# A change to a kernel

A Trainium2 kernel in Tile for eight cores. Each change is traced through the code before it is run; then its result is given, and at the end why.

## The inputs

From the reference program:

~~~python
D_MODEL = 1024
BATCH = 1
SEQ = 256
DEPTH = 2
GRID_W = 64
CTX_LEN = 256
N_MOD = 9
RET_HEADS = 4
RET_DK = 256
RET_DV = 512
RET_CHUNK = 128
ATT_HEADS = 8
ATT_KV_HEADS = 2
ATT_HD = 128
Q_BLOCK = 128
FFN_DIM = 2816
ROPE_THETA = 10000.0
EPS = 1e-6
N_RET = (DEPTH + 1) // 2
N_ATT = DEPTH // 2
ADA_SCALE = 0.5
kernel_name = "hybrid_retention_gqa_macaron_dit"
F32 = jnp.float32
_drawn_inputs = setup_float32
def setup_float32(seed: int = 0) -> dict:
    key = jax.random.key(0)
    ks = jax.random.split(key, 20)
    D = D_MODEL
    nrm = lambda k, shp, fan: jax.random.normal(k, shp, F32) * fan ** -0.5
    ret_in = RET_HEADS * (2 * RET_DK + 2 * RET_DV)
    att_in = (ATT_HEADS + 2 * ATT_KV_HEADS) * ATT_HD
    base = jnp.log(-jnp.log1p(-(2.0 ** (-5.0 - jnp.arange(RET_HEADS, dtype=F32)))))
    return {
        "x": jax.random.normal(ks[0], (BATCH, SEQ, D), F32),
        "c": jax.random.normal(ks[1], (BATCH, D), F32),
        "ctx": jax.random.normal(ks[2], (BATCH, CTX_LEN, D), F32),
        "c_ctx": jax.random.normal(ks[3], (D,), F32),
        "ada_w": nrm(ks[4], (DEPTH, D, N_MOD * D), D) * ADA_SCALE,
        "ada_b": 0.01 * jax.random.normal(ks[5], (DEPTH, N_MOD * D), F32),
        "norm_g": 1.0 + 0.02 * jax.random.normal(ks[6], (DEPTH, 3, D), F32),
        "ffn_w1": nrm(ks[7], (DEPTH, 2, D, 2 * FFN_DIM), D),
        "ffn_w2": nrm(ks[8], (DEPTH, 2, FFN_DIM, D), FFN_DIM),
        "ret_w_in": nrm(ks[9], (N_RET, D, ret_in), D),
        "ret_w_out": nrm(ks[10], (N_RET, RET_HEADS * RET_DV, D), RET_HEADS * RET_DV),
        "ret_decay_f": base[None] + 0.01 * jax.random.normal(ks[11], (N_RET, RET_HEADS), F32),
        "ret_decay_b": base[None] + 0.01 * jax.random.normal(ks[12], (N_RET, RET_HEADS), F32),
        "att_w_qkv": nrm(ks[13], (N_ATT, D, att_in), D),
        "att_w_o": nrm(ks[14], (N_ATT, ATT_HEADS * ATT_HD, D), ATT_HEADS * ATT_HD),
        "att_q_gain": 1.0 + 0.02 * jax.random.normal(ks[15], (N_ATT, ATT_HD), F32),
        "att_k_gain": 1.0 + 0.02 * jax.random.normal(ks[16], (N_ATT, ATT_HD), F32),
        "final_g": 1.0 + 0.02 * jax.random.normal(ks[17], (D,), F32),
    }
def setup_float32(seed=0):
    import zlib
    import numpy as np
    out = dict(_drawn_inputs(seed))
    spreads = {}
    factors = {'ada_b': 4.237, 'norm_g': 5.705, 'att_q_gain': 8.0, 'att_k_gain': 8.0, 'final_g': 2.869}
    for name, (base, spread) in spreads.items():
        noise = np.random.default_rng([zlib.crc32(name.encode()), seed]).standard_normal(out[name].shape)
        drawn = base * np.exp(spread * noise) if base else spread * noise
        out[name] = __import__('jax').numpy.asarray(drawn.astype(out[name].dtype))
    for name, factor in factors.items():
        out[name] = (out[name] * factor).astype(out[name].dtype)
    return out
def setup_inputs():
    return {k: jnp.asarray(v).astype(jnp.bfloat16) for k, v in setup_float32(0).items()}
~~~

## The kernel

This version passes the check below. Parts that the changes do not touch are left out, as marked.

~~~python
import numpy as np
import concourse.bass as bass
from concourse import mybir
BF = mybir.dt.bfloat16
F16 = mybir.dt.float16
F32 = mybir.dt.float32
ALU = mybir.AluOpType
AF = mybir.ActivationFunctionType
ALL = ("core_a", "core_b", "hbm")
T = 256
EPS = 1e-6
HSC = 2.0 ** -5
OSC = 2.0 ** -8
def input_shard_spec():
    return {
        "x": (None, None, ALL),
        "ctx": (None, None, ALL),
        "c": (None, ALL),
        "c_ctx": (ALL,),
        "ada_w": (None, ALL, None),
        "norm_g": (None, None, ALL),
        "final_g": (ALL,),
# ... lines 23 to 45 left out
class Order:
    def __init__(self):
        self.now, self.gens, self.flags = 0.0, [], {}
    def spawn(self, gen, prio, ready=None, flag=None):
        self.gens.append([self.now if ready is None else ready, prio, gen, flag, False])
    def set_prio(self, prio):
        self.cur[1] = prio
    def up(self, name):
        return name in self.flags and self.flags[name] <= self.now
    def raise_flag(self, name, after=0.0):
        self.flags[name] = self.now + after
    def run(self):
        while self.gens:
            best = None
            for g in self.gens:
                t = g[0]
                if g[3] is not None:
                    if g[3] not in self.flags:
                        continue
                    t = max(t, self.flags[g[3]])
                key = (max(t, self.now), g[1] - 100 * g[4])
                if best is None or key < best[0]:
                    best = (key, g)
            assert best is not None, [(g[1], g[3]) for g in self.gens]
            (t, _), g = best
            self.now = t
            self.cur = g
            try:
                r = next(g[2])
            except StopIteration:
                self.gens.remove(g)
                continue
            self.now += r[0]
            g[0] = self.now + r[1]
            g[3] = r[2] if len(r) > 2 else None
            g[4] = len(r) > 3
def kernel(tc, ins, outs):
    nc = tc.nc
    with tc.manual_schedule():
        _kernel(tc, nc, ins, outs[0])
def _kernel(tc, nc, ins, out):
    V, S, G, PE, SP = nc.vector, nc.scalar, nc.gpsimd, nc.tensor, nc.sync
# ... lines 88 to 97 left out
    GRP = [list(range(8))]
    MM = 0.125
    with tc.sbuf_pool(name="w", bufs=1) as wp, tc.sbuf_pool(name="st", bufs=1) as st, \
            tc.sbuf_pool(name="tmp", bufs=2) as tp, \
            tc.psum_pool(name="ps", bufs=6) as pp, tc.psum_pool(name="pt", bufs=2) as pq:
        def psum(w=512, dt=F32):
            return pp.tile([128, w], dt, name="ps", tag="ps")
        def psmall(w, dt=F32):
            return pq.tile([128, w], dt, name="pt", tag="pt")
        NR = 29
        rows = st.tile([64, 128], BF, name="rows")
        V.memset(rows[0:2, :], 0.0)
        xin = [st.tile([128, 2, 128], BF, name=f"xin{s}") for s in range(2)]
        ids = st.tile([128, 256], F16, name="ids")
        dec = st.tile([128, 2], BF, name="dec")
        pm = st.tile([128, 8], F32, name="pm")
        ident, rotm = ids[:, 0:128], ids[:, 128:256]
        ada = [wp.tile([128, 9 * 1024], BF, name=f"ada{l}") for l in range(2)]
        w1 = [[None, None], [None, None]]
        w2 = [[None, None], [None, None]]
        for l, f in ((0, 0), (0, 1), (1, 0)):
            w1[l][f] = wp.tile([128, 8, 704], BF, name=f"w1_{l}{f}")
            w2[l][f] = wp.tile([128, 3, 1024], BF, name=f"w2_{l}{f}")
        wri = wp.tile([128, 8, 1024], BF, name="wri")
        wro = wp.tile([128, 2, 1024], BF, name="wro")
        cs = st.tile([128, 2, 256], F16, name="cs")
        ccol = st.tile([128, 2], BF, name="ccol")
        dtab = st.tile([128, 3, 512], BF, name="dtab")
        zero1 = st.tile([128, 1], F32, name="zero1")
        V.memset(zero1[:], 0.0)
        dum = st.tile([128, 1], F32, name="dum")
# ... lines 129 to 141 left out
        S.dma_start(out=dec[:, 1:2], in_=ins["ret_decay_b"][:, :].to_broadcast([128, 1]))
        S.dma_start(out=dtab[:, 2, :], in_=d_dm[:, :])
        SP.dma_start(out=rows[26:27, :], in_=ins["final_g"][:].unsqueeze(0))
        SP.dma_start(out=rows[27:28, :], in_=ins["att_q_gain"][:, :])
        SP.dma_start(out=rows[28:29, :], in_=ins["att_k_gain"][:, :])
        pend = []
        def load(dst, src, depth=2, after=None):
            i = SP.dma_start(out=dst, in_=src)
            if after is not None or len(pend) >= depth:
                tc.add_manual_dep(i.ins, after.ins.name if after is not None else pend[-depth], mybir.DependencyInfo(
                    mybir.DependencyClass.Sync, mybir.DependencyReason.DATA), reason="pace the weight loads")
            pend.append(i.ins.name)
        def load_w1(l, f, gs=(0, 1), khs=(0, 1), after=None):
            v = ins["ffn_w1"][l, f, :, :].rearrange("(k p) (g n) -> p k g n", p=128, g=2)
            for g in gs:
                for kh in khs:
                    load(w1[l][f][:, 4 * kh:4 * kh + 4, 352 * g:352 * g + 352],
                         v[:, 4 * kh:4 * kh + 4, g, bass.ds(pid * 352, 352)],
                         after=after)
        def load_w2(l, f, after=None):
            v = ins["ffn_w2"][l, f, :, :]
            load(w2[l][f][:, 0:2, :], v[0:256, :].rearrange("(k p) n -> p k n", p=128), after=after)
            load(w2[l][f][0:96, 2, :], v[256:352, :])
        def load_ret():
            v = ins["ret_w_in"][0, :, :].rearrange("(k p) n -> p k n", p=128)
            hd = pid // 2
            load(wri[:, :, 256:512], v[:, :, bass.ds(hd * 256 + 1024, 256)])
            load(wri[:, :, 0:256], v[:, :, bass.ds(hd * 256, 256)])
            load(wri[:, :, 512:768], v[:, :, bass.ds(pid * 256 + 2048, 256)])
            load(wri[:, :, 768:1024], v[:, :, bass.ds(pid * 256 + 4096, 256)])
            load(cs[:], d_ret[:, :, :])
        load_w1(0, 0, gs=(0,), khs=(0,))
        def load_ada(l, j0, j1):
            for j in range(j0, j1):
                load(ada[l][:, 1024 * j:1024 * j + 1024], ins["ada_w"][l, :, 1024 * j:1024 * j + 1024])
        def early_loads(after):
            load_w2(0, 0, after=after)
            load_ada(0, 3, 9)
            load_ret()
            load(pm[:], d_pid[bass.ds(pid, 1), :, :].rearrange("o p f -> (o p) f"))
            load(wro[:], ins["ret_w_out"][0, :, :].rearrange("(k p) n -> p k n", p=128))
            load_w1(0, 1)
            load_w2(0, 1)
            load_ada(1, 0, 9)
            load_w1(1, 0)
            load_w2(1, 0)
        lt = wp.tile([128, 8192], BF, name="wri2", tag="wri")
        wqk = lt[:, 0:3072].rearrange("p (k n) -> p k n", k=8)
        wao = lt[:, 3072:4096]
        csa = st.tile([128, 2, 256], F32, name="csa", tag="csa")
        lt = wp.tile([128, 9 * 1024], BF, name="late", tag="ada0")
        w1[1][1] = lt[:, 0:5632].rearrange("p (k n) -> p k n", k=8)
        w2[1][1] = lt[:, 5632:8704].rearrange("p (k n) -> p k n", k=3)
        def late_loads():
            v = ins["att_w_qkv"][0, :, :].rearrange("(k p) n -> p k n", p=128)
            kv = pid // 4
            load(wqk[:, :, 128:256], v[:, :, bass.ds(kv * 128 + 1024, 128)])
            load(wqk[:, :, 256:384], v[:, :, bass.ds(kv * 128 + 1280, 128)])
            load(wqk[:, :, 0:128], v[:, :, bass.ds(pid * 128, 128)])
            load(wao, ins["att_w_o"][0, :, :])
            load(csa[:], d_att[:, :, :])
            load_w1(1, 1)
            load_w2(1, 1)
        H = [st.tile([128, 8, T + 1], F16, name=f"H{s}") for s in range(2)]
        R = [st.tile([128, 8, T], F16, name=f"R{s}") for s in range(2)]
        FO = R[1]
        NSUM = 14
        SU = [st.tile([128, 8, 2], F32, name=f"SU{i}") for i in range(NSUM)]
        MJ = [(0, 0, 3), (0, 3, 9), (1, 0, 9)]
        RM = [st.tile([128, 8, 2 * (j1 - j0)], F32, name=f"RM{i}") for i, (l, j0, j1) in enumerate(MJ)]
        nsum = [0]
        od = Order()
        ones_b = st.tile([128, 1], BF, name="ones_b")
        V.memset(ones_b[:], 1.0)
        cols = st.tile([128, NR], F32, name="cols")
        identb = st.tile([128, 128], BF, name="identb")
        sc4 = st.tile([128, 4], BF, name="sc4")
        scf = st.tile([128, 2], F32, name="scf")
# ... lines 220 to 223 left out
        X = [st.tile([128, T], F32, name=f"X{s}") for s in range(2)]
        mod = st.tile([128, 18, 2], F32, name="mod")
        gsc = st.tile([128, 6, 2], F32, name="gsc")
        gat = st.tile([128, 6, 2], F32, name="gat")
        gw = st.tile([128, 6], F32, name="gw")
        V.memset(gw[:], 0.5)
        V.memset(gw[:, 1:5:3], 1.0)
        with tc.collective(replica_groups=GRP, shared_outs=[t[:] for t in H + R + SU + RM], sems=44) as cc:
            sems = list(cc.sems)
            def gather(dst, src):
                sem = sems.pop(0)
                inc = cc.remote_dma_broadcast_einops(dst, src, remote_sem=sem, repeat="R p f -> S p R f")
                cc.wait_inc(sem, inc, acquire=[dst])
            def alltoall(dst, src):
                sem = sems.pop(0)
                inc = cc.remote_dma_broadcast_einops(dst, src, remote_sem=sem, rearrange="R p S f -> S p R f")
                cc.wait_inc(sem, inc, acquire=[dst])
            def modulation(i):
                l, j0, j1 = MJ[i]
                n = j1 - j0
                p = psmall(32 * n)
                for j in range(j0, j1):
                    for r in range(8):
                        o = (j - j0) * 8 + r
                        PE.matmul(p[:, 4 * o:4 * o + 4], lhsT=ada[l][:, 1024 * j + 128 * r:1024 * j + 128 * r + 128],
                                  rhs=sc4[:], start=True, stop=True)
                    if i:
                        yield (0.5, 0.0)
                lo = tp.tile([128, 8 * n, 2], F32, name="mlo", tag="mlo", bufs=1)
                src = tp.tile([128, 8, 2 * n], F32, name="msrc", tag=f"msrc{i}", bufs=1)
                pv = p[:].rearrange("p (o q) -> p o q", q=4)
                V.tensor_copy(lo[:], pv[:, :, 2:4])
                w = V.tensor_tensor(src[:].rearrange("p r (j s) -> p r j s", s=2),
                                pv[:, :, 0:2].rearrange("p (j r) s -> p r j s", r=8),
                                lo[:].rearrange("p (j r) s -> p r j s", r=8), op=ALU.add)
                alltoall(RM[i][:], src[:])
                if i == 0:
                    load_w1(0, 0, gs=(0,), khs=(1,), after=w)
                    load_w1(0, 0, gs=(1,))
                yield (0.0, 2.0)
                mj = mod[:, 9 * l + j0:9 * l + j1, :]
                V.tensor_reduce(mj, RM[i][:].rearrange("p r (j s) -> p j s r", s=2), axis=mybir.AxisListType.X, op=ALU.add)
                V.tensor_tensor(mj, mj, cols[:, 2 + 9 * l + j0:2 + 9 * l + j1].unsqueeze(2).to_broadcast([128, n, 2]),
                                op=ALU.add)
                sets = {0: ((0, 1),), 1: ((1, 3),), 2: ((3, 6),)}[i]
                for k, e in sets:
                    V.scalar_tensor_tensor(gsc[:, k:e, :], mod[:, 3 * k + 1:3 * e:3, :], 1.0,
                                           cols[:, 20 + k:20 + e].unsqueeze(2).to_broadcast([128, e - k, 2]),
                                           op0=ALU.add, op1=ALU.mult)
                    V.tensor_tensor(gat[:, k:e, :], mod[:, 3 * k + 2:3 * e:3, :],
                                    gw[:, k:e].unsqueeze(2).to_broadcast([128, e - k, 2]), op=ALU.mult)
                od.raise_flag(f"mod{i}")
            nhalf = st.tile([128, 2], F32, name="nhalf")
            V.memset(nhalf[:], -0.5)
            epst = {}
            def eps_tile(v):
                if v not in epst:
                    epst[v] = st.tile([128, 1], F32, name=f"eps{len(epst)}")
                    V.memset(epst[v][:], v)
                return epst[v][:]
            for e in (EPS * HSC * HSC / 8, EPS * OSC * OSC / 2, EPS):
                eps_tile(e)
            def rsqrt(v, name, dt=F16):
                r = st.tile([128, 2], dt, name=name)
                G.tensor_tensor(r[:], v, nhalf[:], op=ALU.pow)
                return r
            def bcast_tok(r, n, name):
                pb = psmall(128 * n)
                for b in range(n):
                    PE.matmul(pb[:, 128 * b:128 * b + 128], lhsT=r[:, b:b + 1].to_broadcast([128, 128]),
                              rhs=ident, start=True, stop=True)
                rb = tp.tile([128, 128 * n], F32, name=name, tag="rb%d" % n, bufs=4)
                S.activation(rb[:], pb[:], AF.Copy)
                return rb
            def send_sums(sq_list, scale, eps):
# ... lines 299 to 305 left out
                own = st.tile([128, 2], F32, name=f"own{i}")
# ... lines 307 to 312 left out
            def token_total(i, masked=False):
                tot = st.tile([128, 2], F32, name=f"tot{i}")
                src = SU[i][:].rearrange("p r b -> p b r")
                if masked:
                    sel = st.tile([128, 2, 8], F32, name=f"sel{i}")
                    V.tensor_tensor(sel[:], src, pm[:].unsqueeze(1).to_broadcast([128, 2, 8]), op=ALU.mult)
                    src = sel[:]
                V.tensor_reduce(tot[:], src, axis=mybir.AxisListType.X, op=ALU.add)
                return tot
            def norm(s, n):
                src = tp.tile([128, T + 1], F16, name="hsrc", tag="hsrc%d" % s)
                if n:
                    S.activation(src[:, 0:T], X[s][:], AF.Copy, scale=gsc[:, n, s:s + 1])
                else:
                    w = V.tensor_scalar(src[:, 0:T], X[s][:], gsc[:, n, s:s + 1], None, op0=ALU.mult)
                    if s == 0:
                        early_loads(w)
                i = 9 * (n // 3) + 3 * (n % 3)
                V.tensor_copy(src[:, T:T + 1], mod[:, i, s:s + 1])
                gather(H[s][:], src[:])
                key = f"rbc{s}{n}"
                res[key] = []
                if n:
                    sq = tp.tile([128, T], BF, name="xsq", tag="xsq")
                    S.activation(sq[:], X[s][:], AF.Square)
                    od.spawn(close(key, sq, None), -100, ready=od.now + 2.5)
                    yield (0.0, 5.0)
                else:
                    od.spawn(close(key, None, first_sums[s]), -100, ready=od.now + 2.0)
                    yield (0.0, 3.5)
                return key
            res = {}
            def close(key, sq, i):
                if sq is not None:
                    i = norm_sums(sq)
                    yield (0.1, 2.4)
                tot = token_total(i)
                r = rsqrt(tot[:], f"r{i}")
                yield (0.0, 1.1)
                res[key] += [r, bcast_tok(r, 2, "rbc")]
                od.raise_flag(key, 0.4)
            first_sums = {}
            def norm_sums(sq):
                return send_sums([sq[:]], HSC * HSC / 1024.0, EPS * HSC * HSC / 8)
            def reduce_add(s, n, pe=False):
                g = gat[:, n, s:s + 1]
                if pe:
                    p = psum(T)
                    for k in range(8):
                        PE.matmul(p[:], lhsT=ident, rhs=R[s][:, k, :], start=(k == 0), stop=(k == 7))
                    V.scalar_tensor_tensor(X[s][:], p[:], g, X[s][:], op0=ALU.mult, op1=ALU.add)
                    return
                a = tp.tile([128, 4, T], F16, name="ra", tag="ra", bufs=1)
                b = tp.tile([128, 2, T], F16, name="rb_", tag="rb_", bufs=1)
                V.tensor_tensor(a[:], R[s][:, 0:4, :], R[s][:, 4:8, :], op=ALU.add)
                V.tensor_tensor(b[:], a[:, 0:2, :], a[:, 2:4, :], op=ALU.add)
                for h in range(2):
                    V.scalar_tensor_tensor(X[s][:], b[:, h, :], g, X[s][:], op0=ALU.mult, op1=ALU.add)
            def project_out(s, lhs, rhs, scale=None):
                n = len(lhs)
                src = tp.tile([128, 8, T], F16, name="ysrc", tag="ysrc", bufs=1)
                ps = []
                for q in range(4):
                    p = psum(512)
                    ps.append(p)
                    for a in range(n - 1):
                        PE.matmul(p[:, 0:T], lhsT=lhs[a](2 * q), rhs=rhs[a], start=(a == 0), stop=False)
                    yield ((n - 1) * MM, 0.0)
                sc = None
                for q in range(4):
                    p = ps[q]
                    PE.matmul(p[:, 0:T], lhsT=lhs[n - 1](2 * q), rhs=rhs[n - 1], start=False, stop=True)
                    for a in range(n):
                        PE.matmul(p[:, T:2 * T], lhsT=lhs[a](2 * q + 1), rhs=rhs[a], start=(a == 0), stop=(a == n - 1))
                    if scale is not None and sc is None:
                        yield (0.0, 0.0, scale[0])
                        sc = scale[1][0]
                    dst = src[:, 2 * q:2 * q + 2, :]
                    pv = p[:].rearrange("p (d t) -> p d t", d=2)
                    if sc is not None:
                        V.tensor_tensor(dst, pv, sc[:].unsqueeze(1).to_broadcast([128, 2, T]), op=ALU.mult)
                    elif q == 1:
                        V.tensor_copy(dst, pv)
                    else:
                        S.activation(dst, pv, AF.Copy)
                    yield ((n + 1) * MM, 0.0)
                alltoall(R[s][:], src[:])
            def ffn(s, l, f, fin):
                a_sb = tp.tile([128, 3, T], F16, name="a_sb", tag="a_sb")
                HT = ((0, 128), (1, 128), (2, 96))
                pend_, late = [], []
                def evacuate(ht, hp, acc):
                    rbc = res[fin][1]
                    tg = tp.tile([128, T], F32, name="tg", tag="tg", bufs=3)
                    tu = tp.tile([128, T], F16, name="tu", tag="tu", bufs=3)
                    bb = tp.tile([128, 2], F32, name="bb", tag="bb", bufs=3)
                    V.tensor_tensor(tg[0:hp, :], acc[0][0:hp, 0:T], rbc[0:hp, :], op=ALU.mult)
                    S.activation(bb[0:hp, 0:1], acc[0][0:hp, T:T + 1], AF.Copy)
                    S.activation(tg[0:hp, :], tg[0:hp, :], AF.Silu, bias=bb[0:hp, 0:1])
                    V.tensor_tensor(tu[0:hp, :], acc[1][0:hp, 0:T], rbc[0:hp, :], op=ALU.mult)
                    S.activation(bb[0:hp, 1:2], acc[1][0:hp, T:T + 1], AF.Copy)
                    if late:
                        late.pop()()
                    late.append(lambda: V.scalar_tensor_tensor(a_sb[0:hp, ht, :], tu[0:hp, :], bb[0:hp, 1:2],
                                                               tg[0:hp, :], op0=ALU.add, op1=ALU.mult))
                for ht, hp in HT:
                    acc = []
                    for g in range(2):
                        p = psum(T + 1)
                        c0 = 352 * g + 128 * ht
                        for k in range(8):
                            PE.matmul(p[0:hp, :], lhsT=w1[l][f][:, k, c0:c0 + hp], rhs=H[s][:, k, :],
                                      start=(k == 0), stop=(k == 7))
                        acc.append(p)
                        yield (8 * MM, 0.0)
                    pend_.append((ht, hp, acc))
                    if ht and not od.up(fin):
                        yield (0.0, 0.0, fin)
                    while pend_ and od.up(fin):
                        evacuate(*pend_.pop(0))
                late.pop()()
                yield (0.0, 1.2)
                W = w2[l][f]
                yield from project_out(s, [lambda o, ht=ht, hp=hp: W[0:hp, ht, 128 * o:128 * o + 128] for ht, hp in HT],
                                       [a_sb[0:hp, ht, :] for ht, hp in HT])
            def values(s, W, c0, width, r, name, v):
                pb = psum(width)
                for k in range(8):
                    PE.matmul(pb[:], lhsT=H[s][:, k, T:T + 1].to_broadcast([128, 128]),
                              rhs=W[:, k, c0:c0 + width], start=(k == 0), stop=(k == 7))
                bv = tp.tile([128, width], F32, name="bv", tag="bv")
                S.activation(bv[:], pb[:], AF.Copy)
                rf = tp.tile([128, 2], F32, name="rf", tag="rf", bufs=4)
                V.tensor_copy(rf[:], r[:])
                yield (8 * MM * width / 256, 0.0)
                for b in range(2):
                    p = psum(width)
                    for k in range(8):
                        PE.matmul(p[:], lhsT=H[s][:, k, 128 * b:128 * b + 128], rhs=W[:, k, c0:c0 + width],
                                  start=(k == 0), stop=(k == 7))
                    V.scalar_tensor_tensor(v[:, b, :], p[:], rf[:, b:b + 1], bv[:], op0=ALU.mult, op1=ALU.add)
                    yield (8 * MM * width / 256, 0.0)
            def proj_mm(s, W, c0):
                p = psum(T + 1)
                for k in range(8):
                    PE.matmul(p[:], lhsT=W[:, k, c0:c0 + 128], rhs=H[s][:, k, :], start=(k == 0), stop=(k == 7))
                return p
            def proj_ev(p, rbc):
                u = tp.tile([128, T], F32, name="pu", tag="pu", bufs=3)
                b = tp.tile([128, 1], F32, name="pb", tag="pb", bufs=8)
                V.tensor_tensor(u[:], p[:, 0:T], rbc[:], op=ALU.mult)
                S.activation(b[:], p[:, T:T + 1], AF.Copy)
                return u, b
            mxx = st.tile([128, 2, 256], F32, name="mxx")
            mxc = st.tile([128, 2, 256], F32, name="mxc")
            def masks():
                lnk = float(np.log(OSC / 16.0))
                lg = st.tile([128, 2], F32, name="lg")
                bias = st.tile([128, 3], F32, name="mbias")
                nlb = st.tile([128, 1], F32, name="nlb")
                V.memset(bias[:, 2:3], lnk)
                e = [tp.tile([128, 512], F32, name=f"e{i}", tag=("ra", "sg")[i], bufs=1) for i in range(2)]
                S.activation(lg[:], dec[:], AF.Exp)
                V.tensor_scalar(lg[:], lg[:], -1.0, None, op0=ALU.mult)
                V.tensor_scalar(bias[:, 0:2], lg[:], 256.0, lnk, op0=ALU.mult, op1=ALU.add)
                V.tensor_scalar(nlb[:], lg[:, 1:2], -1.0, None, op0=ALU.mult)
                fx, fc = mxx[:].rearrange("p i t -> p (i t)"), mxc[:].rearrange("p i t -> p (i t)")
                S.activation(fc, dtab[:, 2, :], AF.Exp, scale=lg[:, 0:1], bias=bias[:, 0:1])
                S.activation(e[1][:], dtab[:, 2, :], AF.Exp, scale=nlb[:], bias=bias[:, 1:2])
                d0, d1, d2 = dtab[:, 0, :], dtab[:, 1, :], dtab[:, 2, :]
                V.tensor_scalar(d0, d2, 0.0, 1e30, op0=ALU.is_lt, op1=ALU.mult)
                V.tensor_scalar(d1, d2, 0.0, 1e30, op0=ALU.is_gt, op1=ALU.mult)
                V.tensor_tensor(d0, d0, d2, op=ALU.max)
                V.scalar_tensor_tensor(d1, d2, -1.0, d1, op0=ALU.mult, op1=ALU.max)
                S.activation(fx, d0, AF.Exp, scale=lg[:, 0:1], bias=bias[:, 2:3])
                S.activation(e[0][:], d1, AF.Exp, scale=lg[:, 1:2], bias=bias[:, 2:3])
                S.activation(dum[:], zero1[:], AF.Silu)
                def add():
                    V.tensor_tensor(fx, fx, e[0][:], op=ALU.add)
                    V.tensor_tensor(fc, fc, e[1][:], op=ALU.add)
                return add
            ret_k, ret_v = {}, {}
            def retention(s, fin):
                qk, rbc = [], None
                for nm, c0 in (("k", 256), ("q", 0)):
                    ps = []
                    for i in range(2):
                        ps.append(proj_mm(s, wri, c0 + 128 * i))
                        yield (8 * MM, 0.0)
                    if rbc is None:
                        yield (0.0, 0.0, fin)
                        r, rbc = res[fin]
                    d = tp.tile([128, 2, T], F16, name=f"ret_{nm}{s}", tag=f"ret_{nm}{s}", bufs=1)
                    for i in range(2):
                        u, b = proj_ev(ps[i], rbc)
                        S.activation(d[:, i, :], u[:], AF.Identity, bias=b[:])
                    if s == 0:
                        w = tp.tile([128, 2, T], F16, name=f"rot_{nm}", tag=f"rot_{nm}", bufs=1)
                        m = [tp.tile([128, 2, T], F16, name=f"rm{i}", tag=f"rm{i}", bufs=1) for i in range(2)]
                        cos, sin = cs[:, 0, :], cs[:, 1, :]
                        V.tensor_tensor(m[0][:], d[:], cos.unsqueeze(1).to_broadcast([128, 2, T]), op=ALU.mult)
                        V.tensor_tensor(m[1][:], d[:], sin.unsqueeze(1).to_broadcast([128, 2, T]), op=ALU.mult)
                        V.tensor_tensor(w[:, 0, :], m[0][:, 0, :], m[1][:, 1, :], op=ALU.subtract)
                        V.tensor_tensor(w[:, 1, :], m[0][:, 1, :], m[1][:, 0, :], op=ALU.add)
                        d = w
                    qk.append(d)
                ret_k[s], q = qk
                ret_v[s] = tp.tile([128, 2, 256], F16, name=f"ret_v{s}", tag=f"ret_v{s}", bufs=1)
                yield from values(s, wri, 512, 256, r, f"ret_v{s}", ret_v[s])
                od.raise_flag(f"retkv{s}", 0.5)
                sg = tp.tile([128, 2, T], F32, name="sg", tag="sg", bufs=1)
                for i in range(2):
                    p = proj_mm(s, wri, 768 + 128 * i)
                    u, b = proj_ev(p, rbc)
                    S.activation(sg[:, i, :], u[:], AF.Silu, bias=b[:])
                    yield (8 * MM, 0.0)
                blocks = [(1, i, mxc if s == 0 else mxx) for i in range(2)]
                if s == 0:
                    blocks = [(0, i, mxx) for i in range(2)] + blocks
                P = []
                for (ks, i, M) in blocks:
                    p = psum(T)
                    for d in range(2):
                        PE.matmul(p[:], lhsT=ret_k[ks][:, d, 128 * i:128 * i + 128], rhs=q[:, d, :],
                                  start=(d == 0), stop=(d == 1))
                    t = tp.tile([128, T], F16, name="rP", tag="rP", bufs=4)
                    V.tensor_tensor(t[:], p[:], M[:, i, :], op=ALU.mult)
                    P.append(t)
                yield (2 * len(blocks) * MM, 0.6, None, True)
                go = tp.tile([128, 2, T], F16, name="go", tag="go", bufs=1)
                sqs = []
                for d in range(2):
                    p = psum(T)
                    for a, (ks, i, M) in enumerate(blocks):
                        PE.matmul(p[:], lhsT=ret_v[ks][:, i, 128 * d:128 * d + 128], rhs=P[a][:],
                                  start=(a == 0), stop=(a == len(blocks) - 1))
                    sq = tp.tile([128, T], BF, name="osq", tag="osq")
                    S.activation(sq[:], p[:], AF.Square)
                    sqs.append(sq[:])
                    V.tensor_tensor(go[:, d, :], p[:], sg[:, d, :], op=ALU.mult)
                yield (2 * len(blocks) * MM, 0.9, None, True)
                i = send_sums(sqs, 1.0 / 512.0, EPS * OSC * OSC / 2)
                sc_ = {}
                def close_o():
                    tot = token_total(i, masked=True)
                    ro = rsqrt(tot[:], f"r{i}")
                    yield (0.0, 1.1)
                    sc_[0] = bcast_tok(ro, 2, "rob")
                    od.raise_flag(f"rob{s}", 0.3)
                od.spawn(close_o(), -100, ready=od.now + 2.4)
                yield (0.2, 1.8)
                yield from project_out(s, [lambda o, k=k: wro[:, k, 128 * o:128 * o + 128] for k in range(2)],
                                       [go[:, k, :] for k in range(2)], scale=(f"rob{s}", sc_))
            gains = {"q": cols[:, 27:28], "k": cols[:, 28:29]}
            kall = st.tile([128, 512], F16, name="kall")
            att_v = [st.tile([128, 2, 128], F16, name=f"att_v{s}") for s in range(2)]
            def headnorm(p, rbc, gain, dst, rope, name):
                u, b = proj_ev(p, rbc)
                sq = tp.tile([128, T], BF, name="hsq", tag="hsq")
                S.activation(sq[:], u[:], AF.Square, bias=b[:])
                gb = tp.tile([128, 1], F32, name="gb", tag="gb", bufs=3)
                V.tensor_tensor(gb[:], b[:], gain, op=ALU.mult)
                w = tp.tile([128, T], F32, name="hw", tag="hw", bufs=2)
                S.activation(w[:], u[:], AF.Identity, scale=gain, bias=gb[:])
                yield (0.0, 1.2)
                p = psmall(2)
                for a in range(2):
                    PE.matmul(p[:, a:a + 1], lhsT=sq[:, 128 * a:128 * a + 128], rhs=ones_b[:], start=True, stop=True)
                tot = st.tile([128, 2], F32, name=name + "_t")
                S.activation(tot[:], p[:], AF.Identity, scale=1.0 / 128.0, bias=eps_tile(EPS))
                r = rsqrt(tot[:], name)
                yield (0.1, 1.0)
                rb = bcast_tok(r, 2, "hrb")
                if not rope:
                    V.tensor_tensor(dst, w[:], rb[:], op=ALU.mult)
                    yield (0.1, 0.7)
                else:
                    wn = tp.tile([128, T], F16, name="wn", tag="wn")
# ... lines 591 to 594 left out
                    m0 = tp.tile([128, T], F32, name="am0", tag="am0", bufs=1)
                    m1 = tp.tile([128, T], F32, name="am1", tag="am1", bufs=1)
# ... lines 597 to 600 left out
                od.raise_flag(name)
            def att_ctx(fin):
                p = proj_mm(1, wqk, 128)
                yield (8 * MM, 0.0)
                yield (0.0, 0.0, fin)
                r, rbc = res[fin]
                od.spawn(headnorm(p, rbc, gains["k"], kall[:, 256:512], False, "ak1"), -100)
                yield from values(1, wqk, 256, 128, r, "att_v1", att_v[1])
                od.raise_flag("av1", 0.5)
            def attention(fin):
                q = tp.tile([128, T], F16, name="att_q", bufs=1)
# ... lines 612 to 625 left out
                ISQ = 128.0 ** -0.5
                pT = tp.tile([128, 4, T], F16, name="pT", bufs=1)
                pes = []
                for b in range(2):
                    p = psum(512)
                    PE.matmul(p[:], lhsT=q[:, 128 * b:128 * b + 128], rhs=kall[:], start=True, stop=True)
                    mx = tp.tile([128, 1], F32, name="mx")
                    V.tensor_reduce(mx[:], p[:], axis=mybir.AxisListType.X, op=ALU.max)
                    V.tensor_scalar(mx[:], mx[:], -ISQ, None, op0=ALU.mult)
                    pe_ = tp.tile([128, 512], F16, name="pe_")
                    rs = tp.tile([128, 1], F32, name="rs")
                    S.activation(pe_[:], p[:], AF.Exp, bias=mx[:], scale=ISQ, accum_out=rs[:])
                    pes.append((pe_, rs))
                for b in range(2):
                    pe_, rs = pes[b]
                    V.reciprocal(rs[:], rs[:])
                    V.tensor_scalar(pe_[:], pe_[:], rs[:], None, op0=ALU.mult)
                    pt = psum(512, F16)
                    for a in range(4):
                        PE.transpose(pt[:, 128 * a:128 * a + 128], pe_[:, 128 * a:128 * a + 128], ident)
                    V.tensor_copy(pT[:, :, 128 * b:128 * b + 128], pt[:].rearrange("p (a t) -> p a t", a=4))
                S.activation(dum[:], zero1[:], AF.Silu)
                po = psum(T)
                for a in range(4):
                    PE.matmul(po[:], lhsT=att_v[a // 2][:, a % 2, :], rhs=pT[:, a, :], start=(a == 0), stop=(a == 3))
                o = tp.tile([128, T], F16, name="att_o", bufs=1)
                S.activation(o[:], po[:], AF.Copy)
                src = tp.tile([128, 8, T], F16, name="ysrc", tag="ysrc", bufs=1)
                for q4 in range(4):
                    p = psum(512)
                    for d in range(2):
                        o_ = 2 * q4 + d
                        PE.matmul(p[:, T * d:T * d + T], lhsT=wao[:, 128 * o_:128 * o_ + 128], rhs=o[:],
                                  start=True, stop=True)
                    dst, pv = src[:, 2 * q4:2 * q4 + 2, :], p[:].rearrange("p (d t) -> p d t", d=2)
                    if q4 % 2:
                        V.tensor_copy(dst, pv)
                    else:
                        S.activation(dst, pv, AF.Copy)
                alltoall(R[0][:], src[:])
            A2A = 3.2
            def stream(s):
                p = 1 - s
                fin = yield from norm(s, 0)
                yield from ffn(s, 0, 0, fin)
                yield (0.0, A2A, "mod1", True)
                od.set_prio(2 + p)
                reduce_add(s, 0)
                fin = yield from norm(s, 1)
                if s == 0:
                    yield (0.0, 0.0, "retkv1")
                yield from retention(s, fin)
                if s == 0:
                    late_loads()
                yield (0.0, A2A, None, True)
                od.set_prio(4 + p)
                reduce_add(s, 1)
                fin = yield from norm(s, 2)
                yield from ffn(s, 0, 1, fin)
                yield (0.0, A2A, "mod2", True)
                od.set_prio(6 + p)
                reduce_add(s, 2)
                fin = yield from norm(s, 3)
                yield from ffn(s, 1, 0, fin)
                yield (0.0, A2A, None, True)
                od.set_prio(8 + p)
                reduce_add(s, 3)
                fin = yield from norm(s, 4)
                if s == 1:
                    yield from att_ctx(fin)
                    return
                yield from attention(fin)
                yield (0.0, A2A, None, True)
                reduce_add(0, 4, pe=True)
                fin = yield from norm(0, 5)
                yield from ffn(0, 1, 1, fin)
                yield (0.0, A2A, None, True)
                reduce_add(0, 5, pe=True)
                sq = tp.tile([128, T], BF, name="xsq", tag="xsq")
                S.activation(sq[:], X[0][:], AF.Square)
                xf = tp.tile([128, T], F16, name="xf", bufs=1)
                fgs = st.tile([128, 1], F32, name="fgs")
                V.tensor_scalar(fgs[:], cols[:, 26:27], HSC, None, op0=ALU.mult)
                S.activation(xf[:], X[0][:], AF.Copy, scale=fgs[:])
                pf = psum(T, F16)
                for b in range(2):
                    PE.transpose(pf[:, 128 * b:128 * b + 128], xf[:, 128 * b:128 * b + 128], ident)
                fsrc = tp.tile([128, T], F16, name="fsrc", bufs=1)
                V.tensor_copy(fsrc[:], pf[:])
                gather(FO[:], fsrc[:])
                i = norm_sums(sq)
                tot = token_total(i)
                rf = rsqrt(tot[:], f"r{i}", F32)
                for b in range(2):
                    ob = tp.tile([128, 8, 128], BF, name="ob")
                    src = FO[:].rearrange("p r (b f) -> p b r f", b=2)[:, b]
                    if b:
                        V.tensor_scalar(ob[:], src, rf[:, b:b + 1], None, op0=ALU.mult)
                    else:
                        S.activation(ob[:], src, AF.Copy, scale=rf[:, b:b + 1])
                    (SP if b else S).dma_start(out=out[0, 128 * b:128 * b + 128, :],
                                               in_=ob[:].rearrange("p r f -> p (r f)"))
            m0 = modulation(0)
            next(m0)
            add_masks = masks()
            for s in (1, 0):
                px = psmall(256, BF)
                for b in range(2):
                    PE.transpose(px[:, 128 * b:128 * b + 128], xin[s][:, b, :], identb[:])
                V.tensor_copy(X[s][:], px[:])
                sq = tp.tile([128, T], BF, name="xsq", tag="xsq")
                V.tensor_tensor(sq[:], X[s][:], X[s][:], op=ALU.mult)
                first_sums[s] = sq
            pr = psmall(64, BF)
            PE.transpose(pr[:, 0:NR], rows[0:NR, :], identb[0:NR, 0:NR])
            V.tensor_copy(cols[:], pr[:, 0:NR])
            V.tensor_scalar(cols[:, 20:26], cols[:, 20:26], HSC, None, op0=ALU.mult)
            for s in (1, 0):
                first_sums[s] = norm_sums(first_sums[s])
            warm = psum(512)
            for i in range(14):
                PE.matmul(warm[:], lhsT=identb[:], rhs=ada[0][:, 0:512], start=True, stop=True)
            for _ in m0:
                pass
            od.now = 9.0
            od.spawn(stream(1), 0)
            od.spawn(stream(0), 1)
            def late_masks():
                add_masks()
                yield (0.0, 0.0)
            od.spawn(late_masks(), 4, ready=11.0)
            od.spawn(modulation(1), -1, ready=19.0)
            od.spawn(modulation(2), -1, ready=58.0)
            od.run()
~~~

## The check

Each version is built for the chip and then run in the instruction-level simulator with its race detector on. The run must end, and the outputs must be finite and agree with the reference within bounds. A version can fail by a data race, a semaphore race, a deadlock, NaN or inf, wrong values, a read of memory that it has not written, or a refusal by the build. The simulator fills memory that was never written with NaN and refuses most reads of bytes that still belong to an earlier tile. Tile gives a tile its slot at its first write; tiles of one tag take their slots in the order in which the code first writes them, while other ready work may be reordered; a deadlock over slots is found when the kernel is built.

## Change 1, to the kernel above

~~~diff
--- before.py
+++ after.py
@@ -145,7 +145,7 @@
         SP.dma_start(out=rows[27:28, :], in_=ins["att_q_gain"][:, :])
         SP.dma_start(out=rows[28:29, :], in_=ins["att_k_gain"][:, :])
         pend = []
-        def load(dst, src, depth=2, after=None):
+        def load(dst, src, depth=3, after=None):
             i = SP.dma_start(out=dst, in_=src)
             if after is not None or len(pend) >= depth:
                 tc.add_manual_dep(i.ins, after.ins.name if after is not None else pend[-depth], mybir.DependencyInfo(
@@ -472,6 +472,11 @@
                 nlb = st.tile([128, 1], F32, name="nlb")
                 V.memset(bias[:, 2:3], lnk)
                 e = [tp.tile([128, 512], F32, name=f"e{i}", tag=("ra", "sg")[i], bufs=1) for i in range(2)]
+                d0, d1, d2 = dtab[:, 0, :], dtab[:, 1, :], dtab[:, 2, :]
+                V.tensor_scalar(d0, d2, 0.0, 1e30, op0=ALU.is_lt, op1=ALU.mult)
+                V.tensor_scalar(d1, d2, 0.0, 1e30, op0=ALU.is_gt, op1=ALU.mult)
+                V.tensor_tensor(d0, d0, d2, op=ALU.max)
+                V.scalar_tensor_tensor(d1, d2, -1.0, d1, op0=ALU.mult, op1=ALU.max)
                 S.activation(lg[:], dec[:], AF.Exp)
                 V.tensor_scalar(lg[:], lg[:], -1.0, None, op0=ALU.mult)
                 V.tensor_scalar(bias[:, 0:2], lg[:], 256.0, lnk, op0=ALU.mult, op1=ALU.add)
@@ -479,11 +484,6 @@
                 fx, fc = mxx[:].rearrange("p i t -> p (i t)"), mxc[:].rearrange("p i t -> p (i t)")
                 S.activation(fc, dtab[:, 2, :], AF.Exp, scale=lg[:, 0:1], bias=bias[:, 0:1])
                 S.activation(e[1][:], dtab[:, 2, :], AF.Exp, scale=nlb[:], bias=bias[:, 1:2])
-                d0, d1, d2 = dtab[:, 0, :], dtab[:, 1, :], dtab[:, 2, :]
-                V.tensor_scalar(d0, d2, 0.0, 1e30, op0=ALU.is_lt, op1=ALU.mult)
-                V.tensor_scalar(d1, d2, 0.0, 1e30, op0=ALU.is_gt, op1=ALU.mult)
-                V.tensor_tensor(d0, d0, d2, op=ALU.max)
-                V.scalar_tensor_tensor(d1, d2, -1.0, d1, op0=ALU.mult, op1=ALU.max)
                 S.activation(fx, d0, AF.Exp, scale=lg[:, 0:1], bias=bias[:, 2:3])
                 S.activation(e[0][:], d1, AF.Exp, scale=lg[:, 1:2], bias=bias[:, 2:3])
                 S.activation(dum[:], zero1[:], AF.Silu)
@@ -493,7 +493,7 @@
                 return add
             ret_k, ret_v = {}, {}
             def retention(s, fin):
-                qk, rbc = [], None
+                rbc = None
                 for nm, c0 in (("k", 256), ("q", 0)):
                     ps = []
                     for i in range(2):
@@ -515,11 +515,15 @@
                         V.tensor_tensor(w[:, 0, :], m[0][:, 0, :], m[1][:, 1, :], op=ALU.subtract)
                         V.tensor_tensor(w[:, 1, :], m[0][:, 1, :], m[1][:, 0, :], op=ALU.add)
                         d = w
-                    qk.append(d)
-                ret_k[s], q = qk
-                ret_v[s] = tp.tile([128, 2, 256], F16, name=f"ret_v{s}", tag=f"ret_v{s}", bufs=1)
-                yield from values(s, wri, 512, 256, r, f"ret_v{s}", ret_v[s])
-                od.raise_flag(f"retkv{s}", 0.5)
+                    if nm == "q":
+                        q = d
+                        break
+                    ret_k[s] = d
+                    ret_v[s] = tp.tile([128, 2, 256], F16, name=f"ret_v{s}", tag=f"ret_v{s}", bufs=1)
+                    yield from values(s, wri, 512, 256, r, f"ret_v{s}", ret_v[s])
+                    od.raise_flag(f"retkv{s}", 0.5)
+                    if s == 1:
+                        od.set_prio(3.5)
                 sg = tp.tile([128, 2, T], F32, name="sg", tag="sg", bufs=1)
                 for i in range(2):
                     p = proj_mm(s, wri, 768 + 128 * i)
@@ -665,30 +669,30 @@
                 alltoall(R[0][:], src[:])
             A2A = 3.2
             def stream(s):
-                p = 1 - s
+                first = 1 - s
                 fin = yield from norm(s, 0)
                 yield from ffn(s, 0, 0, fin)
                 yield (0.0, A2A, "mod1", True)
-                od.set_prio(2 + p)
+                od.set_prio(2 + first)
                 reduce_add(s, 0)
                 fin = yield from norm(s, 1)
                 if s == 0:
                     yield (0.0, 0.0, "retkv1")
                 yield from retention(s, fin)
-                if s == 0:
+                if s == 1:
                     late_loads()
                 yield (0.0, A2A, None, True)
-                od.set_prio(4 + p)
+                od.set_prio(4 + s)
                 reduce_add(s, 1)
                 fin = yield from norm(s, 2)
                 yield from ffn(s, 0, 1, fin)
                 yield (0.0, A2A, "mod2", True)
-                od.set_prio(6 + p)
+                od.set_prio(6 + s)
                 reduce_add(s, 2)
                 fin = yield from norm(s, 3)
                 yield from ffn(s, 1, 0, fin)
                 yield (0.0, A2A, None, True)
-                od.set_prio(8 + p)
+                od.set_prio(8 - s)
                 reduce_add(s, 3)
                 fin = yield from norm(s, 4)
                 if s == 1:
@@ -727,7 +731,6 @@
                                                in_=ob[:].rearrange("p r f -> p (r f)"))
             m0 = modulation(0)
             next(m0)
-            add_masks = masks()
             for s in (1, 0):
                 px = psmall(256, BF)
                 for b in range(2):
@@ -742,8 +745,9 @@
             V.tensor_scalar(cols[:, 20:26], cols[:, 20:26], HSC, None, op0=ALU.mult)
             for s in (1, 0):
                 first_sums[s] = norm_sums(first_sums[s])
+            add_masks = masks()
             warm = psum(512)
-            for i in range(14):
+            for i in range(7):
                 PE.matmul(warm[:], lhsT=identb[:], rhs=ada[0][:, 0:512], start=True, stop=True)
             for _ in m0:
                 pass
@@ -754,6 +758,6 @@
                 add_masks()
                 yield (0.0, 0.0)
             od.spawn(late_masks(), 4, ready=11.0)
-            od.spawn(modulation(1), -1, ready=19.0)
+            od.spawn(modulation(1), -1, ready=23.0)
             od.spawn(modulation(2), -1, ready=58.0)
             od.run()
~~~

### Trace

1. The diff in order.
   - `load` pacing goes from depth 2 to 3: SP DMA dependencies only.
   - In `masks`, the `d0`/`d1` block moves above the `lg` Exp: `dtab`, VectorE.
   - In `retention`, `values` (tile `ret_v`) and flag `retkv{s}` move into the "k" trip, ahead of q. Stream 1 then calls `set_prio(3.5)`. This reorders code around tags `sg`, `rP`, `go` and `ps`.
   - `stream`: `p` becomes `first`, the priorities based on 4 and 6 are swapped, and `late_loads` runs from stream 1. It touches tags `wri` and `ada0`.
   - `masks()` moves below `norm_sums`, warm matmuls go from 14 to 7, and modulation(1) moves from 19.0 to 23.0.

2. Depth: `pend[-depth]` is read only if `len(pend) >= depth` or `after` is given. With `after`, the `after.ins.name` branch is taken. The fourth load therefore waits on the first and indexing stays legal. Destinations are separate tiles or disjoint slices of one tile, and the late tiles that reuse slots get the pool's own waits. Closed.

3. `masks`: do the moved VectorE lines change what the Exps read? `d0` and `d1` write `dtab[:, 0:2]`, while `fc` and `e[1]` read `dtab[:, 2, :]`, which nobody rewrites. `fx` and `e[0]` still follow `d0`/`d1`. The `bias` columns and `nlb` are still written before use. `add_masks` is bound before `late_masks` is spawned. Closed.

4. `retention` names: in the k trip, `r, rbc = res[fin]` runs before `values`, and `ret_k[s] = d` is set. The q trip sets `q` and breaks. Every name is bound, so this part holds.

5. The scheduling must be run by hand, because `Order` fixes code order under `manual_schedule`. The key is `(max(t, now), prio - 100*flagged)`.
   - 9.0: both streams run `norm`; the closes are ready at 11.0 and the streams at 12.5.
   - 11.0: closes start, then `late_masks` runs, so `e[1]` (tag `sg`) is read before any retention.
   - 12.5–18.5: stream 1 does six ffn groups, then is delayed to 19.7. Stream 0 does two groups up to 20.5.
   - 20.5–23.0: stream 1 is in `project_out`. Modulation(1) takes 23.0–26.0, and stream 1 finishes at 26.5, ready again at 29.7. In `ps`, stream 0's two accumulators plus four projection tiles make 6 of 6 slots; stream 0 evacuates before allocating a seventh.
   - 26.5–30.5: stream 0 does its other four groups, and `mod1` is raised at 28.5. At 30.5 stream 1 takes priority 2 and runs `norm(1,1)`: close at 33.0, stream at 35.5. Stream 0 projects from 31.7 to 34.8 and is ready at 38.0.

6. Continuing into retention.
   - 35.5–37.5: stream 1 issues two k projections, then waits for `rbc11`, which is up at 38.0.
   - 38.0: stream 0 takes priority 3 and runs `norm(0,1)`: close at 40.5, stream at 43.0. Stream 1 runs `values` from 38 to 41, interrupted at 41.0 by close01 until 41.1. It raises `retkv1` for 41.6 and sets priority 3.5.
   - 41.1–43.1: stream 1 issues its two q projections.
   - 43.1: stream 0 (3) beats stream 1 (3.5) and does k projections to 45.1. Its `rbc01` is not yet up, because close01 resumes at 44.1 and is next due at 45.2. Stream 0 blocks on `fin`.
   - 45.1–47.1: stream 1 evacuates q, allocates `sg`, and issues both gate Silus: `S.activation(sg[:, i, :], u[:], AF.Silu, bias=b[:])`. `rbc01` is raised for 46.5.
   - 47.1: stream 0 wins again: k evacuation, `values` to 50.1, q to 52.1, gates to 54.1.

   The tie at 38.0 could fall the other way by rounding. Stream 1 then runs to 39 first and still writes its gates before stream 0 does, so the order of the two `sg` tiles is unchanged.

7. Question: is stream 1's `sg` free when stream 0 writes its own? The tile is `tag="sg", bufs=1`. Its last reader is `V.tensor_tensor(go[:, d, :], p[:], sg[:, d, :], op=ALU.mult)`. At 47.1 stream 1 has written `sg` but not issued that line. Stream 0 writes its `sg` at 52.1–54.1, so its first Silu on ScalarE must wait until stream 1's `go` products are done.

8. Where does stream 1's `go` come in VectorE's order? After the gates, stream 0 emits four score blocks and `yield (2 * len(blocks) * MM, 0.6, None, True)`: now is 55.1, ready at 55.7. Stream 1 emits its two score blocks at 55.1: now is 55.6, ready at 56.2. At 55.7 stream 0 resumes and emits its `go` products, ahead of stream 1's.
   - ScalarE: stream 0's Silu waits for stream 1's `go` products to release `sg`.
   - VectorE: stream 0's `go` product waits for that Silu.
   - VectorE: stream 1's `go` product is queued behind stream 0's. The Trainium skill's PSUM page states that the ScalarE and VectorE queues are strict FIFO.

   The three close a cycle. Tag `go`, also `bufs=1`, adds a second bar: stream 0's `go` comes first in code, so stream 1's must wait for its release.

9. Does any line break the cycle? `sg` has a single buffer, and `retkv1` is now raised before stream 1's q projections, so it no longer keeps stream 0 out until q is done. In the earlier code stream 1 held priority 2 against 3, and the flag came after q, so stream 1 ran ahead through its gates and `go` products. Here `set_prio(3.5)` inverts that, while the `fin` wait lets stream 1's gates in first. The suspicion stands.

10. Remaining places. `late_loads` at the end of stream 1 is written after stream 0's last `wri` projections (54.1), and modulation(1) has read `ada[0]` long before. `rP` has four slots: stream 1's two score tiles wait on stream 0's value matmuls, which depend on no later VectorE work, so that alone clears. The lines left out of `send_sums` contain no yield that this order needs, since it is called as a plain function.

11. Ranking: the `sg` cycle between ScalarE and VectorE follows from the deterministic code order and does not depend on run timing. No earlier race, unwritten read or value change was found. The forecast is a deadlock over the single `sg` slot, most likely found when the kernel is built.

Verdict before the run: it deadlocks (chance of passing: 5 in 100).

### Result

The version deadlocked.

~~~text
concourse.bass_interp.DeadlockException: Deadlock detected!
Tile go_1061 (needed by I-1069, InstTensorTensor from kernel.py::556) is waiting for a slot of tag 'go' (without tag= or offset=, a tile's tag is its name) of pool 'tmp' (bufs=1); all of that tag's slots are held by go_910.
If the tiles on a line above must be live at the same time, raise bufs= for their tag or give some of them another tag.
Core 0, ins I-1077, InstTensorTensor from kernel.py::556 deadlocked waiting for instruction I-1069, InstTensorTensor from kernel.py::556 to start in instruction I-1077
Core 0, ins I-1146, InstTensorTensor from kernel.py::318 deadlocked waiting for instruction I-1077, InstTensorTensor from kernel.py::556 to start in instruction I-1146
Core 0, ins I-1147, InstTensorReduce from kernel.py::320 deadlocked waiting for instruction I-1146, InstTensorTensor from kernel.py::318 to complete in instruction I-1147
Core 0, ins I-1149, InstTensorTensor from kernel.py::288 deadlocked waiting for instruction I-1147, InstTensorReduce from kernel.py::320 to complete in instruction I-1149
Core 0, ins I-1168, InstTensorCopy from kernel.py::255 deadlocked waiting for instruction I-1147, InstTensorReduce from kernel.py::320 to start in instruction I-1168
Core 0, ins I-1169, InstTensorTensor from kernel.py::256 deadlocked waiting for instruction I-1168, InstTensorCopy from kernel.py::255 to complete in instruction I-1169
Core 0, ins I-1170, InstRemoteDMABroadcastHostgenTriggerAnt from kernel.py::239 deadlocked waiting for instruction I-1169, InstTensorTensor from kernel.py::256 to complete in instruction I-1170
Core 0, ins I-1170, InstRemoteDMABroadcastHostgenTriggerAnt from kernel.py::239 deadlocked waiting for instruction I-1149, InstTensorTensor from kernel.py::288 to start in instruction I-1170
Core 0, ins I-1171, InstRemoteWaitInc from kernel.py::240 deadlocked waiting for instruction I-1170, InstRemoteDMABroadcastHostgenTriggerAnt from kernel.py::239 to complete in instruction I-1171
[cut]
~~~

## Trying a fix

The uncut lines say `go_1061` waits for the single `go` slot held by `go_910`. I-1069 and I-1077, eight numbers apart, fit stream 0's four-block products; so `go_910` is stream 1's, unlike step 8. With the tie at 38.0 going to stream 1, its scores start at 47.1 and its products at 48.6. `od.set_prio(3.5)` then starves its `project_out`: only the first matmuls are written at 56.3-56.8, before stream 0's products at 57.2. The later matmuls reading `go_910` follow stream 0's `close_o` broadcast on TensorE, which needs I-1149, behind I-1077 on VectorE. A second `go` buffer alone leaves three plus four `ps` tiles for six slots, and split `ysrc` writes. Both `go` tiles must fit, and stream 1 must project after stream 0, as the swapped priorities and `late_loads` intend.

~~~diff
--- before.py
+++ after.py
@@ -544,5 +544,5 @@
                     P.append(t)
                 yield (2 * len(blocks) * MM, 0.6, None, True)
-                go = tp.tile([128, 2, T], F16, name="go", tag="go", bufs=1)
+                go = tp.tile([128, 2, T], F16, name="go", tag="go", bufs=2)
                 sqs = []
                 for d in range(2):
@@ -565,5 +565,5 @@
                     od.raise_flag(f"rob{s}", 0.3)
                 od.spawn(close_o(), -100, ready=od.now + 2.4)
-                yield (0.2, 1.8)
+                yield (0.2, 1.8, "ret0" if s == 1 else None)
                 yield from project_out(s, [lambda o, k=k: wro[:, k, 128 * o:128 * o + 128] for k in range(2)],
                                        [go[:, k, :] for k in range(2)], scale=(f"rob{s}", sc_))
@@ -680,5 +680,7 @@
                     yield (0.0, 0.0, "retkv1")
                 yield from retention(s, fin)
-                if s == 1:
+                if s == 0:
+                    od.raise_flag("ret0")
+                else:
                     late_loads()
                 yield (0.0, A2A, None, True)
~~~

Stream 0's products take the second `go` slot, and stream 1 writes no `project_out` line until stream 0's is complete, so `ps` and `ysrc` are used by one projection at a time. Stream 0 needs nothing of stream 1 after `retkv1`, so the flag adds no circle. The extra buffer costs 1 KiB per partition. `late_loads` still follows all `wri` reads. The remaining risk is a later interleaving under the swapped priorities, especially in the attention lines left out. Chance of passing: 80 in 100.

The patched version passed the check.

The run confirms that the two `go` slots and the `ret0` wait together clear the deadlock; neither was tested alone, and nothing was run on a chip. The patch cures the fault. It gives up stream 1's `project_out` overlapping stream 0's retention.

"Both `go` tiles must fit" holds for this order; with stream 1 projecting first, one slot could do. "Stream 0 needs nothing of stream 1 after `retkv1`" is false: `attention` later needs stream 1's `kall` half and `att_v[1]`. I-1149 is not itself on VectorE: it is the GpSimd `pow` of `rsqrt`, and it waits for I-1147, which with I-1146 stands behind I-1077 on VectorE. Single-slot `sg` still rests on the 38.0 tie going to stream 1, and the patch does nothing to fix that order.

## Why change 1 failed

The deciding rule is the slot rule plus the fixed order: a tile's slot is freed by its last access, here a read, and under `tc.manual_schedule()` each engine keeps its instructions in code order, so one that waits holds up those behind it. So the last readers of the first tile may not stand behind anything that waits for the second. Before the change, stream 1's priority 2 against 3, with `retkv1` raised after q, likely kept its readers ahead.

On a chip. The build stops while the instructions are being ordered, so no program exists and nothing reaches a chip.

The trace in hindsight. The deadlock was foreseen, but by a wrong cause: the `sg` cycle of steps 7 to 9 and 11 is not the reported one.

Step 6 took "38.0: stream 0 takes priority 3" first, and dismissed the other resolution because the order of the two `sg` tiles stays the same. That order does stay, but it does not settle the cycle. With the tie resolved for stream 1, its `go` products are written before stream 0's gates, so the `sg` cycle does not arise.

Step 8, "stream 0's `go` comes first in code", is false. The step did name the single `go` slot.

Step 10, "stream 1's two score tiles wait on stream 0's value matmuls", is reversed: two of stream 0's four `rP` tiles wait on stream 1's.

Step 11's "over the single `sg` slot" should be the `go` slot.

Step 10 rested partly on the left-out `send_sums`. The patched version keeps `late_loads` at the end of stream 1, and its `ret0` wait is what makes sure that it follows stream 0's `wri` reads.

To carry over. When a change swaps priorities between two generated instruction streams, find for every tag they share whose slots cannot hold both streams' tiles the first owner's last reader, and check that neither it nor anything it waits for stands on a queue behind something that waits for the second owner's first write. Where a tie in the schedule can fall either way, run both orders for every such tag.
